# Fetching the MLP-down weight sums two chunks ahead, and moving spill and sum traffic to the GpSimd DMA queue

A Trainium2 kernel in Tile, reviewed for correctness before it was run.

## The reference

~~~python
import jax, jax.numpy as jnp
from jax import lax
import numpy as np
D_MODEL = 2048
BATCH = 1
SEQ = 256
DEPTH = 1
D_RNN = 2048
N_RNN_BLOCKS = 8
RNN_BLOCK = D_RNN // N_RNN_BLOCKS
CONV_WIDTH = 4
LRU_C = 8.0
N_Q_HEADS = 32
N_KV_HEADS = 4
HEAD_DIM = 64
Q_GROUP = N_Q_HEADS // N_KV_HEADS
WINDOW = 128
ATTN_BLOCK = 128
ROPE_THETA = 10000.0
D_FF = 4 * D_MODEL
RMS_EPS = 1e-6
NEG_INF = -1e30
IN_SPLITS = (D_RNN, D_RNN, N_Q_HEADS * HEAD_DIM, N_KV_HEADS * HEAD_DIM, N_KV_HEADS * HEAD_DIM, D_MODEL, D_MODEL)
IN_OFFSETS = tuple(int(o) for o in np.cumsum(IN_SPLITS)[:-1])
D_IN = int(sum(IN_SPLITS))
kernel_name = "hybrid_rglru_swa_sink_gated_block"
def rmsnorm(x, g):
    xf = x.astype(jnp.float32)
    y = xf * lax.rsqrt(jnp.mean(xf * xf, axis=-1, keepdims=True) + RMS_EPS)
    return (y * g.astype(jnp.float32)).astype(x.dtype)
def rope(x, positions):
    half = HEAD_DIM // 2
    inv_freq = ROPE_THETA ** (-jnp.arange(0, HEAD_DIM, 2, dtype=jnp.float32) / HEAD_DIM)
    ang = positions.astype(jnp.float32)[..., None] * inv_freq
    cos = jnp.cos(ang)[:, :, None, :]
    sin = jnp.sin(ang)[:, :, None, :]
    xf = x.astype(jnp.float32)
    x1, x2 = xf[..., :half], xf[..., half:]
    out = jnp.concatenate([x1 * cos - x2 * sin, x2 * cos + x1 * sin], axis=-1)
    return out.astype(x.dtype)
def causal_depthwise_conv(x, w, b):
    S = x.shape[1]
    xp = jnp.pad(x, ((0, 0), (CONV_WIDTH - 1, 0), (0, 0)))
    y = b
    for k in range(CONV_WIDTH):
        y = y + xp[:, k:k + S] * w[k]
    return y
def rg_lru(x, positions, w_a, b_a, w_x, b_x, lam):
    B, S, _ = x.shape
    xf = x.astype(jnp.float32)
    xb = xf.reshape(B, S, N_RNN_BLOCKS, RNN_BLOCK)
    r = jax.nn.sigmoid(jnp.einsum('bsni,nij->bsnj', xb, w_a.astype(jnp.float32)).reshape(B, S, D_RNN) + b_a)
    i = jax.nn.sigmoid(jnp.einsum('bsni,nij->bsnj', xb, w_x.astype(jnp.float32)).reshape(B, S, D_RNN) + b_x)
    log_a = -LRU_C * r * jax.nn.softplus(-lam.astype(jnp.float32))
    a = jnp.exp(log_a)
    mult = jnp.sqrt(-jnp.expm1(2.0 * log_a))
    reset = (positions == 0)[..., None]
    a = jnp.where(reset, 0.0, a)
    mult = jnp.where(reset, 1.0, mult)
    b = mult * (i * xf)
    def combine(left, right):
        a_l, b_l = left
        a_r, b_r = right
        return a_l * a_r, a_r * b_l + b_r
    _, h = lax.associative_scan(combine, (a, b), axis=1)
    return h.astype(x.dtype)
def sliding_window_sink_attention(q, k, v, sinks):
    B, S = q.shape[0], q.shape[1]
    T = ATTN_BLOCK
    NB = S // T
    scale = HEAD_DIM ** -0.5
    qb = q.reshape(B, NB, T, N_KV_HEADS, Q_GROUP, HEAD_DIM) * scale
    kb = k.reshape(B, NB, T, N_KV_HEADS, HEAD_DIM)
    vb = v.reshape(B, NB, T, N_KV_HEADS, HEAD_DIM)
    pad = ((0, 0), (1, 0), (0, 0), (0, 0), (0, 0))
    kk = jnp.concatenate([jnp.pad(kb, pad)[:, :-1], kb], axis=2)
    vv = jnp.concatenate([jnp.pad(vb, pad)[:, :-1], vb], axis=2)
    scores = jnp.einsum('bnqhgd,bnkhd->bnhgqk', qb, kk).astype(jnp.float32)
    qi = jnp.arange(T)[:, None]
    ki = jnp.arange(2 * T)[None, :]
    dist = qi + T - ki
    band = (dist >= 0) & (dist < WINDOW)
    not_pad = (jnp.arange(NB)[:, None, None] > 0) | (ki >= T)[None]
    valid = (band[None] & not_pad)[None, :, None, None]
    scores = jnp.where(valid, scores, NEG_INF)
    sink = sinks.astype(jnp.float32).reshape(N_KV_HEADS, Q_GROUP)[None, None, :, :, None, None]
    m = jnp.maximum(jnp.max(scores, axis=-1, keepdims=True), sink)
    p = jnp.exp(scores - m)
    denom = jnp.sum(p, axis=-1, keepdims=True) + jnp.exp(sink - m)
    probs = (p / denom).astype(v.dtype)
    out = jnp.einsum('bnhgqk,bnkhd->bnqhgd', probs, vv)
    return out.reshape(B, S, N_Q_HEADS * HEAD_DIM)
def setup_inputs(seed: int = 0) -> dict:
    key = jax.random.key(seed)
    ks = jax.random.split(key, 20)
    f32 = jnp.float32
    L = DEPTH
    def nrm(k, shape, scale):
        return jax.random.normal(k, shape, f32) * scale
    def gain(k):
        return 1.0 + 0.05 * jax.random.normal(k, (L, D_MODEL), f32)
    x = jax.random.normal(ks[0], (BATCH, SEQ, D_MODEL), f32)
    positions = jnp.broadcast_to(jnp.arange(SEQ, dtype=jnp.int32)[None, :], (BATCH, SEQ))
    u = jax.random.uniform(ks[9], (L, D_RNN), f32, 0.9, 0.999)
    a0 = u ** (1.0 / LRU_C)
    lru_lambda = jnp.log(a0) - jnp.log1p(-a0)
    return {
        "x": x,
        "positions": positions,
        "norm_mix_pre": gain(ks[1]),
        "w_in": nrm(ks[2], (L, D_MODEL, D_IN), D_MODEL ** -0.5),
        "conv_w": nrm(ks[3], (L, CONV_WIDTH, D_RNN), CONV_WIDTH ** -0.5),
        "conv_b": nrm(ks[4], (L, D_RNN), 0.01),
        "w_rg_a": nrm(ks[5], (L, N_RNN_BLOCKS, RNN_BLOCK, RNN_BLOCK), RNN_BLOCK ** -0.5),
        "b_rg_a": nrm(ks[6], (L, D_RNN), 0.01),
        "w_rg_x": nrm(ks[7], (L, N_RNN_BLOCKS, RNN_BLOCK, RNN_BLOCK), RNN_BLOCK ** -0.5),
        "b_rg_x": nrm(ks[8], (L, D_RNN), 0.01),
        "lru_lambda": lru_lambda,
        "attn_sinks": nrm(ks[10], (L, N_Q_HEADS), 0.5),
        "w_rnn_proj": nrm(ks[11], (L, D_RNN, D_MODEL), D_RNN ** -0.5),
        "w_attn_proj": nrm(ks[12], (L, N_Q_HEADS * HEAD_DIM, D_MODEL), (N_Q_HEADS * HEAD_DIM) ** -0.5),
        "w_out": nrm(ks[13], (L, D_MODEL, D_MODEL), D_MODEL ** -0.5),
        "norm_mix_post": gain(ks[14]),
        "norm_mlp_pre": gain(ks[15]),
        "w_mlp_up": nrm(ks[16], (L, D_MODEL, D_FF), D_MODEL ** -0.5),
        "w_mlp_down": nrm(ks[17], (L, D_FF, D_MODEL), D_FF ** -0.5),
        "norm_mlp_post": gain(ks[18]),
    }
def reference(x, positions, norm_mix_pre, w_in, conv_w, conv_b, w_rg_a, b_rg_a, w_rg_x, b_rg_x, lru_lambda, attn_sinks, w_rnn_proj, w_attn_proj, w_out, norm_mix_post, norm_mlp_pre, w_mlp_up, w_mlp_down, norm_mlp_post):
    B, S, _ = x.shape
    for l in range(DEPTH):
        h = rmsnorm(x, norm_mix_pre[l])
        proj = h @ w_in[l]
        xr, yr, q, k, v, g_rnn, g_attn = jnp.split(proj, IN_OFFSETS, axis=-1)
        xr = causal_depthwise_conv(xr, conv_w[l], conv_b[l])
        xr = rg_lru(xr, positions, w_rg_a[l], b_rg_a[l], w_rg_x[l], b_rg_x[l], lru_lambda[l])
        y_rnn = xr * jax.nn.gelu(yr)
        q = rope(q.reshape(B, S, N_Q_HEADS, HEAD_DIM), positions)
        k = rope(k.reshape(B, S, N_KV_HEADS, HEAD_DIM), positions)
        v = v.reshape(B, S, N_KV_HEADS, HEAD_DIM)
        y_att = sliding_window_sink_attention(q, k, v, attn_sinks[l])
        mix = jax.nn.sigmoid(g_rnn) * (y_rnn @ w_rnn_proj[l]) + jax.nn.sigmoid(g_attn) * (y_att @ w_attn_proj[l])
        x = x + rmsnorm(mix @ w_out[l], norm_mix_post[l])
        h = rmsnorm(x, norm_mlp_pre[l])
        u = jnp.square(jax.nn.relu(h @ w_mlp_up[l]))
        x = x + rmsnorm(u @ w_mlp_down[l], norm_mlp_post[l])
    return x
_drawn_inputs = setup_inputs
def setup_inputs(seed=0):
    import zlib
    import numpy as np
    out = dict(_drawn_inputs(seed))
    spreads = {}
    factors = {'b_rg_a': 40.888, 'b_rg_x': 23.429, 'attn_sinks': 3.938}
    for name, (base, spread) in spreads.items():
        noise = np.random.default_rng([zlib.crc32(name.encode()), seed]).standard_normal(out[name].shape)
        drawn = base * np.exp(spread * noise) if base else spread * noise
        out[name] = __import__('jax').numpy.asarray(drawn.astype(out[name].dtype))
    for name, factor in factors.items():
        out[name] = (out[name] * factor).astype(out[name].dtype)
    return out
~~~

## The kernel before

This version passed the check below.

Parts that the change does not touch are left out, as marked.

~~~python
import numpy as np
import concourse.bass as bass
import concourse.tile as tile
from concourse import mybir
from concourse.masks import make_identity
F32 = mybir.dt.float32
F32R = mybir.dt.float32r
I32 = mybir.dt.int32
AF = mybir.ActivationFunctionType
ALU = mybir.AluOpType
AX = mybir.AxisListType
P = 128
D = 2048
S = 256
TB = 2
KT = 16
NH, NKV, HD = 32, 4, 64
DFF = 8192
EPS = 1e-6
NEG = -1e30
TWO_PI = 6.283185307179586476925286766559
WRAW, WHALF, T2, HELD = 4, 6, 8, 4
SEVEN = (2, 3, 4, 6, 7, 8, 9, 10, 12, 13)
SUMMED = (3, 4, 7, 8, 10, 13)
PAIRS = 16
def two_pi_parts():
# ... lines 27 to 32 left out
    return parts
class Ordered:
    def __init__(self, engine, pin):
        self.engine, self.pin = engine, pin
    def __getattr__(self, name):
        method = getattr(self.engine, name)
        return lambda *args, **kw: self.pin(method(*args, **kw))
class Stream:
    def __init__(self, nc, pool, chunks, room, room_t, sums, wide, summed):
        self.nc, self.pool, self.chunks, self.room, self.room_t = nc, pool, chunks, room, room_t
        self.sums, self.wide, self.summed = sums, wide, summed
        self.t = {}
        self.raw, self.parts = {}, {}
        self.loaded = self.split = 0
        self.pin = lambda i: i
        self.pin_load = lambda i: i
        self.high_rooms, self.raw_rooms, self.highs = {}, {}, {}
        self.at = 0
    def load_to(self, n):
        while self.loaded < min(n, 2 * len(self.chunks)):
            j = self.loaded
            c = slice(j % 2 * 1024, j % 2 * 1024 + 1024)
            if j in self.raw_rooms:
                t = self.raw_rooms.pop(j)
            elif j < 2 * EXTRA or j // 2 in self.wide:
                if j % 2 == 0:
                    self.place = self.room(j)
                t = self.place[:, c]
            else:
                t = self.pool.tile([P, 1024], F32, tag="wraw", bufs=WRAW, name=f"wraw{j}")
            if j % 2 and j // 2 in self.summed:
                self.nc.sync.dma_start(t[:, 0:512], self.summed[j // 2][:, 1536:2048])
                self.nc.sync.dma_start(t[:, 512:1024], self.chunks[j // 2][:, 1536:2048])
            else:
                self.pin_load(self.nc.sync.dma_start(t, self.chunks[j // 2][:, c]))
            self.raw[j] = t
            self.loaded += 1
    def split_to(self, n):
        while self.split < min(n, 2 * len(self.chunks)):
            j = self.split
            if j // 2 in self.sums:
                self.split_sums(j)
                self.split += 2
                self.next_sums()
                continue
            self.load_to(j + 1)
            self.parts[j] = self.two_parts(self.raw.pop(j), j)
            self.split += 1
    def high_to(self, n):
        for j in range(self.split, n):
            if j in self.highs:
                continue
            self.load_to(j + 1)
            self.highs[j] = self.high(self.raw[j], j)
    def high(self, src, j):
        hi = self.high_rooms.pop(j, None)
        if hi is None:
            hi = self.pool.tile([P, 1024], F32R, tag="whi", bufs=WHALF, name=f"whi{j}")
        self.pin(self.nc.scalar.copy(hi, src))
        return hi
    def two_parts(self, src, j):
        hi = self.highs.pop(j) if j in self.highs else self.high(src, j)
        lo = self.pool.tile([P, 1024], F32R, tag="wlo", bufs=WHALF, name=f"wlo{j}")
        self.last_low = self.pin(self.nc.vector.tensor_tensor(lo, src, hi.bitcast(F32), ALU.subtract))
        return hi, lo
    def next_sums(self):
        i = self.split // 2
        while i < len(self.chunks) and i not in self.sums and i < self.split // 2 + 4:
            i += 1
        if i in self.summed and 2 * i not in self.t:
            t = self.t[2 * i] = self.room_t("t", 2 * i)
            self.nc.sync.dma_start(t, self.summed[i][:, 0:1536])
    def split_sums(self, j):
        self.load_to(j + 2)
        v = Ordered(self.nc.vector, lambda i: self.pin(i))
        a, b = self.raw.pop(j), self.raw.pop(j + 1)
        l, r = slice(0, 512), slice(512, 1024)
        given = j // 2 in self.summed
        t = self.t.pop(j) if given else self.room_t("t", j)
        hi, lo = [self.room_t(part, j) for part in ("thi", "tlo")]
        if not given:
            one, two = t[:, 0:1024], t[:, 1024:1536]
            v.tensor_tensor(one.rearrange("p (a b) -> p a b", a=2), b[:, l].unsqueeze(1).to_broadcast([P, 2, 512]),
                            a.rearrange("p (a b) -> p a b", a=2), ALU.add)
            v.tensor_tensor(b[:, l], t[:, l], a[:, r], ALU.add)
            v.tensor_tensor(two, b[:, l], b[:, r], ALU.add)
        ahi, alo = self.two_parts(a, j)
        bhi, blo = self.two_parts(b, j + 1)
        self.pin(self.nc.scalar.copy(hi, t))
        v.tensor_tensor(lo, t, hi.bitcast(F32), ALU.subtract)
        names = ("T1", "T2", "T3", "T4") if given else ("T1", "T3", "T4", "T2")
        parts = {"B11": (ahi[:, l], alo[:, l]), "B22": (ahi[:, r], alo[:, r]), names[3]: (bhi[:, l], blo[:, l]),
                 "B21": (bhi[:, r], blo[:, r])}
        for i, name in enumerate(names[0:3]):
            c = slice(i * 512, i * 512 + 512)
            parts[name] = hi[:, c], lo[:, c]
        self.parts[j] = parts
    def ahead(self, j):
        self.split_to(j + AHEAD)
        more = sum(i in self.wide for i in range(j // 2 + 1, (j + WHALF + WRAW) // 2 + 1))
        self.load_to(max(2 * EXTRA, j + WHALF) + WRAW + (4 if more > 1 else 0))
    def half(self, run_ahead=True):
        j = self.at
        self.at += 1
        if run_ahead:
            self.ahead(j)
        else:
            self.split_to(j + 1)
        return self.parts.pop(j)
    def seven(self):
        j = self.at
        self.at += 2
        self.ahead(j)
        return self.parts.pop(j)
PRIO = 300
WARM = 7
WARM_ON = 4
AHEAD = 6
HELD_LAST = 5
R2_AT = 2
OPEN, OPEN_ROOMS = 6, 4
WARM_NORM = 6
EXTRA = 5
def layer(tc, x, g_cols, pos_t, pos_row, inv_freq, vecs, sinks, gains, w_kv, w_q, w_xy, w_rg, w_g, w_rp, w_ap, w_out,
# ... lines 157 to 161 left out
    const = enter(tc.tile_pool(name="const", bufs=1))
    wpool = enter(tc.tile_pool(name="w", bufs=2))
    big = enter(tc.tile_pool(name="big", bufs=4))
    ctx_b = ExitStack()
    more = ctx_b.enter_context(tc.tile_pool(name="more", bufs=8, side="right"))
    psa = enter(tc.tile_pool(name="psa", bufs=2, space=bass.MemoryType.PSUM))
    pairs = [psa, psa]
    mm = nc.tensor.matmul
    fix = tc.keep_in_program_order
    def ordered(*args, **kw):
        return fix(mm(*args, **kw))
    chunks = [w_kv[i] for i in range(4)]
    for g in range(NKV):
        chunks += [w_g[16 + 4 * g + i] for i in range(4)]
        chunks += [w_q[4 * g + i] for i in range(4)]
    def xy_chunks(m):
        return [w_xy[4 * m + i] for i in range(4)] + [w_xy[16 + 4 * m + i] for i in range(4)]
    for m in range(4):
        chunks += xy_chunks(m)
        if m < 2:
            chunks += [w_ap[8 * m + i] for i in range(8)]
        if m < 3:
            chunks += [w_rg[m]]
    chunks += [w_g[i] for i in range(4)] + [w_rg[3]] + [w_g[4 + i] for i in range(4)]
    for j in range(4):
        if j < 2:
            chunks += [w_g[8 + 4 * j + i] for i in range(4)]
        chunks += [w_rp[4 * j + i] for i in range(4)]
    chunks += [w_out[i] for i in range(16)]
    sums, apart, summed, ahead_work = set(), set(), {}, []
    shelf = enter(tc.tile_pool(name="shelf", bufs=1, space=bass.MemoryType.DRAM))
    for f in range(2):
        chunks += [w_up[32 * f + i] for i in range(32)]
        for n in range(2):
            sums.update(len(chunks) + i for i in SEVEN)
            if (f, n) == (1, 0):
                apart.update(len(chunks) + i for i in SEVEN if i not in SUMMED)
            for i in SUMMED:
                place = shelf.tile([P, 2048], F32, name=f"sums{f}{n}{i}")
                summed[len(chunks) + i] = place
                ahead_work.append((w_dn[(2 * f + n) * PAIRS + i], place))
            chunks += [w_dn[(2 * f + n) * PAIRS + i] for i in range(PAIRS)]
    def unit(name, dt=F32R, pool=None):
        return (pool or more).tile([P, 4, 2, S], dt, tag="U8", name=name)
    def flat(t):
        return t.rearrange("p a b c -> p (a b c)")
    rooms_t, places_t = [], []
    def room_t(part, j):
        if part == "t":
            if len(places_t) < 2:
                places_t.append(flat(unit(f"t{j}", F32, big))[:, 0:1536])
            places_t.append(places_t.pop(0))
            return places_t[-1]
        return rooms_t[0].tile([P, 1536], F32R, tag=part, bufs=2, name=f"{part}{j}")
    place_sum = []
    def sums_ahead():
        for src, dst in ahead_work:
            a, b = place_sum[0]()
            v = Ordered(nc.vector, lambda i: ws.pin(i))
            l, r = slice(0, 512), slice(512, 1024)
            for t, c in ((a, slice(0, 1024)), (b, slice(1024, 2048))):
                nc.sync.dma_start(t, src[:, c])
            yield
            v.tensor_tensor(a[:, l], b[:, l], a[:, l], ALU.add)
            v.tensor_tensor(b[:, l], b[:, l], a[:, r], ALU.add)
            yield
            v.tensor_tensor(a[:, r], a[:, l], a[:, r], ALU.add)
            v.tensor_tensor(b[:, r], a[:, r], b[:, r], ALU.add)
            yield
            for t, c in ((a, slice(0, 1024)), (b, slice(1024, 2048))):
                nc.sync.dma_start(dst[:, c], t)
            done.append(dst)
            yield
    done = []
    ahead_steps = sums_ahead()
    def work_ahead(whole=False):
        if not place_sum:
            return
        n = len(done)
        if whole and at_work[0] % 4 == 0:
            return
        while True:
            next(ahead_steps, None)
            at_work[0] += 1
            if not whole or len(done) > n or len(done) == len(ahead_work):
                return
    at_work = [0]
    def room_raw(j):
        return flat(unit(f"wraw{j}", F32, more if j < 2 * EXTRA else big))
    ws = Stream(nc, wpool, chunks, room_raw, room_t, sums, apart, summed)
    def units(name):
        return [unit(f"{name}{i}", F32R, big) for i in range(4)]
    def bank(pool, name):
        return pool.tile([P, 512], F32, tag=pool.name, name=name)
    waiting = []
    def pump(n=1):
        for _ in range(n):
            while waiting:
                try:
                    next(waiting[0])
                    break
                except StopIteration:
                    waiting.pop(0)
    def pair(name):
        pool = pairs[0]
        pairs.append(pairs.pop(0))
        return pool.tile([P, 2, 2, S], F32, tag="pair" + pool.name, name=name)
    def a_pair(acts, out, then=None, ps=None, blocks=(0, 1), mm=mm):
# ... lines 270 to 272 left out
        for i, (f, half, hi, lo) in enumerate(parts):
# ... lines 274 to 277 left out
            if i % 2:
                pump()
                if i == 1 and rooms_t:
                    work_ahead()
        n = len(parts)
        for i, (f, half, hi, lo) in enumerate(parts):
            for k in range(8):
# ... lines 285 to 300 left out
    def b_step(banks, acts, kt, hi, lo, last, tbs=(0, 1), mm=mm):
        a = acts[kt // 4][:, kt % 4]
        first = kt == 0
        nb = len(banks[tbs[0]])
        for tb in tbs:
            t = slice(tb * P, tb * P + P)
            for n in range(nb):
                mm(banks[tb][n], a[:, 0, t], hi[:, n * 512 : n * 512 + 512], start=first, stop=False)
# ... lines 309 to 315 left out
    def b_pass512(acts, name, banks=None, often=False):
        banks = banks or [[bank(psb, f"{name}{tb}")] for tb in range(TB)]
        for j in range(8):
            hi, lo = ws.half()
            for i in range(2):
                c = slice(i * 512, i * 512 + 512)
                b_step(banks, acts, 2 * j + i, hi[:, c], lo[:, c], 2 * j + i == KT - 1)
            if often or j % 2:
# ... lines 324 to 327 left out
    order = {}
    def transpose_split(nat, dst, tb, q, ps, fix=lambda i: i):
        t = slice(tb * P, tb * P + P)
        for i in range(4):
            k = 4 * q + i
            fix(nc.tensor.transpose(ps[:, i * P : i * P + P], nat[:, k * P : k * P + P], ident))
        p3 = ps.rearrange("p (a b) -> p a b", a=4)
        hi = dst[q][:, :, 0, t]
        i1 = nc.scalar.copy(hi, p3)
        i2 = nc.vector.tensor_tensor(dst[q][:, :, 1, t], p3, hi.bitcast(F32), ALU.subtract)
        order[tb, q] = i1.ins, i2.ins
    ctx1 = ExitStack()
    pa = ctx1.enter_context(tc.tile_pool(name="pa", bufs=1))
    ctx_ps = ExitStack()
    psb = ctx_ps.enter_context(tc.tile_pool(name="psb", bufs=2, space=bass.MemoryType.PSUM))
    psm = ctx_ps.enter_context(tc.tile_pool(name="psm", bufs=2, space=bass.MemoryType.PSUM))
    def t2(name, dt=F32):
        return pa.tile([P, 512], dt, tag="t2", bufs=T2, name=name)
    x_nat = [flat(unit(f"x{tb}", F32)) for tb in range(TB)]
    x_v = x.rearrange("(t p) d -> t p d", p=P)
    def quarter(q):
        return slice(q * 512, q * 512 + 512)
    pin = ws.pin = tc.keep_in_program_order
    eps = const.tile([P, 1], F32, name="eps")
    nc.vector.memset(eps, EPS)
    ones = pa.tile([P, P], F32, name="ones")
    nc.vector.memset(ones, 1.0)
    gcol = const.tile([P, KT], F32, name="gcol")
    pin(nc.scalar.dma_start(gcol, g_cols))
    def load_x(tb, half):
        c = slice(half * 1024, half * 1024 + 1024)
        return pin(nc.sync.dma_start(x_nat[tb][:, c], x_v[tb][:, c]))
    ws.pin_load = pin
    load_x(0, 0)
# ... lines 362 to 366 left out
    ws.load_to(2 * EXTRA + WRAW)
    ws.pin_load = lambda i: i
    ident = const.tile([P, P], F32, name="ident")
    st = const.tile([P, 32], F32, name="st")
    sq = const.tile([P, 4, TB, 4], F32, name="sqs")
# ... lines 372 to 389 left out
    def square(tb, q, v=False):
        c = quarter(q)
        if v:
            pin(nc.vector.scalar_tensor_tensor(t2("j"), x_nat[tb][:, c], 1.0, x_nat[tb][:, c], ALU.mult, ALU.mult,
                                               accum_out=sq[:, 0, tb, q : q + 1]))
        else:
            pin(nc.scalar.activation(t2("j"), x_nat[tb][:, c], AF.Square, accum_out=sq[:, 0, tb, q : q + 1]))
    def turn(key, ps, tiles):
        xT[key] = ps
        for i, (tb, k) in enumerate(tiles):
            pin(nc.tensor.transpose(ps[:, i * P : i * P + P], x_nat[tb][:, k * P : k * P + P], ident))
    def act(k, part, t=slice(0, S)):
        return hT[k // 4][:, k % 4, part, t]
    def quad(tb, q, low):
        t = slice(tb * P, tb * P + P)
        for i in range(4):
            k = 4 * q + i
            src = xT[tb, q][:, i * P : i * P + P]
            if low:
                pin(nc.vector.scalar_tensor_tensor(act(k, 1, t), src, gcol[:, k : k + 1], act(k, 0, t).bitcast(F32),
                                                   ALU.mult, ALU.subtract))
            else:
                pin(nc.scalar.activation(act(k, 0, t), src, AF.Copy, scale=gcol[:, k : k + 1]))
    def both(j, low):
        for i in range(2):
            k = 2 * j + i
            src = xT[j][:, i * S : i * S + S]
            if low:
                pin(nc.vector.scalar_tensor_tensor(act(k, 1), src, gcol[:, k : k + 1], act(k, 0).bitcast(F32),
                                                   ALU.mult, ALU.subtract))
            else:
                pin(nc.scalar.activation(act(k, 0), src, AF.Copy, scale=gcol[:, k : k + 1]))
    held = []
    def split(n):
        ws.split_to(n)
        while len(held) < n:
            held.append(ws.half(False))
    def kv_hi(j, tb, parts=(0, 1)):
        t = slice(tb * P, tb * P + P)
        high = ws.highs[j] if j in ws.highs else held[j][0]
        for part in parts:
            for i in range(2):
# ... lines 432 to 498 left out
    pos_i = pa.tile([P, TB], I32, name="pos_i")
    ifr = pa.tile([P, 32], F32, name="ifr")
    sink = pa.tile([P, NH], F32, name="sink")
    vec = pa.tile([P, 8, KT], F32, name="vec")
# ... lines 503 to 507 left out
    mask1 = pa.tile([P, S], F32, name="mask1")
# ... lines 509 to 514 left out
    def small(name, shape, dt=F32):
        return pa.tile(shape, dt, name=name)
# ... lines 517 to 564 left out
    v_sb = pa.tile([P, TB, 256], F32, name="v_sb")
    kT = pa.tile([P, NKV, S], F32, name="kT")
# ... lines 567 to 580 left out
    def attention(g, banks):
        qT = pa.tile([P, 4, S], F32, tag="qT", bufs=2, name=f"qT{g}")
# ... lines 583 to 591 left out
        for tb in range(TB):
# ... lines 593 to 601 left out
            stat = pa.tile([P, 4, 8], F32, tag="stat", bufs=3, name="stat")
# ... lines 603 to 662 left out
    for g in range(NKV):
        m1.append(pa.tile([P, TB, 512], F32, tag="m1", bufs=4, name=f"m1{g}"))
# ... lines 665 to 700 left out
    GC = 0.044715
    GS = 0.7978845608028654
    def conv(n, xc):
# ... lines 704 to 714 left out
        xs = pa.tile([P, 2, 2, S], F32R, tag="xs", bufs=2, name="xs")
# ... lines 716 to 792 left out
    for m in range(4):
        recur(m)
        if m == 0:
            pump(99)
            place_sum.append(lambda: [pa.tile([P, 1024], F32, tag="qT", bufs=2, name="pre") for i in range(2)])
            ctx_ps.close()
            psg = ctx1.enter_context(tc.tile_pool(name="psg", bufs=2, space=bass.MemoryType.PSUM))
            pairs.append(ctx1.enter_context(tc.tile_pool(name="psa2", bufs=1, space=bass.MemoryType.PSUM)))
# ... lines 801 to 854 left out
    pb = ctx2.enter_context(tc.tile_pool(name="pb", bufs=1))
    psb = ctx2.enter_context(tc.tile_pool(name="psb2", bufs=4, space=bass.MemoryType.PSUM))
    away = ctx2.enter_context(tc.tile_pool(name="away", bufs=1, space=bass.MemoryType.DRAM))
    ctx3 = ExitStack()
    po = ctx3.enter_context(tc.tile_pool(name="po", bufs=1))
    x1 = po.tile([P, TB, D], F32, name="x1")
    og = po.tile([P, TB, D], F32, name="og")
    x1_away = away.tile([TB, P, D], F32, name="x1_away")
    acc_away = away.tile([TB, P, D], F32, name="acc_away")
    h2_away = away.tile([2, P, 2048], F32, name="h2_away")
    for tb in range(TB):
        nc.sync.dma_start(x1[:, tb, :], x_v[tb])
    gp = po.tile([P, D], F32, name="gp")
# ... lines 868 to 870 left out
    def u2(name):
        return pb.tile([P, 512], F32, tag="u2", bufs=4, name=name)
# ... lines 873 to 950 left out
    def finish_1(banks, rest):
        first = ws.at
        j = max(ws.split, first + 2)
        for i in range(2):
            room = flat(unit("uphi"))
            for k in range(2):
                ws.high_rooms[j + 2 * i + k] = room[:, k * 1024 : k * 1024 + 1024]
        ws.split_to(first + 2)
        ws.pin = fix
        ws.high_to(first + 4)
        room = [pair("ptr") for i in range(2)]
        for q in range(4):
            rooms[0, q] = room[q % 2][:, q // 2].rearrange("p a b -> p (a b)")
        for _ in rest(0, 0):
            pass
        fix(squared(1, 0, 0, banks[0][0]))
        fix(scaled(1, 0, 0, banks[0][0]))
        ws.high_to(first + 5)
        fix(nc.scalar.copy(og[:, 0, quarter(2)], banks[0][0]))
        for _ in rest(0, 1):
            pass
        fix(squared(1, 0, 1, banks[0][1]))
        r = root(0)
        next(r)
        fix(scaled(1, 0, 1, banks[0][1]))
        next(r)
        ws.high_to(first + 6)
        fix(nc.scalar.copy(og[:, 0, quarter(3)], banks[0][1]))
        for q in range(4):
            normed(0, q)
        for _ in rest(1, 0):
            pass
        fix(squared(1, 1, 0, banks[1][0]))
        for q, _ in enumerate(rest(1, 1)):
            turn(0, q)
            if q == 3:
                fix(squared(1, 1, 1, banks[1][1]))
            cast(0, q)
            if q < 3:
                rest_of(0, q)
        r = root(1)
        next(r)
        fix(scaled(1, 1, 0, banks[1][0]))
        rest_of(0, 3)
        next(r)
        fix(nc.scalar.copy(og[:, 1, quarter(2)], banks[1][0]))
        for q in range(3):
            normed(1, q)
        ws.pin = lambda i: i
        for i in range(2):
            room = flat(unit("upraw", F32))
            for k in range(2):
                ws.raw_rooms[first + OPEN + 2 * i + k] = room[:, k * 1024 : k * 1024 + 1024]
# ... lines 1004 to 1008 left out
    b_pass1024(mixT, KT, "o1", finish_1)
    highs = [ws.highs[j] if j in ws.highs else ws.parts[j][0] for j in opening]
    front = [pair("ps") for i in range(2)]
    def ahead_of(tb, block, half):
        t = slice(tb * P, tb * P + P)
        hi = highs[2 * block + half]
        dst = front[block // 2][:, block % 2, :, t]
        for k in range(8):
            kt = half * 8 + k
            fix(mm(dst, hi[:, k * P : k * P + P], h2T[kt // 4][:, kt % 4, :, t], start=tb == 0 and kt == 0, stop=False))
    for block in range(3):
        ahead_of(0, block, 0)
    for q in range(4):
        if q == 2:
            fix(nc.scalar.copy(og[:, 1, quarter(3)], held_bank[0]))
        rooms[1, q] = bank(psb, "ptr")
        turn(1, q)
        cast(1, q)
        rest_of(1, q)
        if q == 0:
            fix(scaled(1, 1, 1, held_bank[0]))
            normed(1, 3)
        if q < 3:
            ahead_of(0, q, 1)
    for half in range(2):
        for block in range(3):
            ahead_of(1, block, half)
    v, sc = Ordered(nc.vector, fix), Ordered(nc.scalar, fix)
    def residual():
        for tb in range(TB):
            for q in range(4):
# ... lines 1040 to 1042 left out
                v.scalar_tensor_tensor(x1[:, tb, c], og[:, tb, c], r1[tb], x1[:, tb, c], ALU.mult, ALU.add)
                yield
                sc.activation(og[:, tb, c], x1[:, tb, c], AF.Square, accum_out=sq[:, 2, tb, q : q + 1])
                sc.dma_start(x1_away[tb][:, c], x1[:, tb, c])
        for tb in range(TB):
            yield
            mean = st[:, 8 + 2 * tb : 9 + 2 * tb]
            v.tensor_reduce(mean, sq[:, 2, tb, :], AX.X, ALU.add)
            v.tensor_scalar(mean, mean, 1.0 / D, EPS, ALU.mult, ALU.add)
            v.tensor_scalar(st[:, 16 + tb : 17 + tb], mean, mean, EPS, ALU.mult, ALU.mult)
    waiting.append(residual())
    ws.pin = fix
    parts = [ws.half(False) for j in range(OPEN)]
    ws.high_to(ws.at + 4)
    pump(4)
    u_first = u2("u")
    for i, (hi, lo) in enumerate(parts):
        block, half = divmod(i, 2)
        for k in range(8):
            kt = half * 8 + k
            ordered(front[block // 2][:, block % 2, 1, :], lo[:, k * P : k * P + P], h2T[kt // 4][:, kt % 4, 0, :],
                    start=False, stop=kt == KT - 1)
        if i == 3:
# ... lines 1066 to 1070 left out
    def plain(name, dt=F32R):
        return rooms_t[0].tile([P, 4, 2, S], dt, tag="plain", bufs=(PAIRS - len(SEVEN)) // 2, name=name)
    def evacuate(p, u, dst):
        v.scalar_tensor_tensor(u, u, 0.0, u, ALU.max, ALU.mult)
        if p not in SEVEN:
            sc.copy(dst[:, :, 0, :], wide(u))
            v.tensor_tensor(dst[:, :, 1, :], wide(u), dst[:, :, 0, :].bitcast(F32), ALU.subtract)
            return
        e = u2("e")
# ... lines 1080 to 1082 left out
        v.tensor_tensor(e4[:, 3], e4[:, 2], u4[:, 3], ALU.add)
        for to, of in ((dst[:, :, 0:3], u4[:, 1:4]), (dst[:, :, 3:7], e4)):
            sc.copy(to[:, 0], of)
            v.tensor_tensor(to[:, 1], of, to[:, 0].bitcast(F32), ALU.subtract)
    def product(b, a, w, begun, tail=False):
        for i, (x, y) in enumerate(((0, 0), (0, 1), (1, 0))):
            ordered(b, a[x], w[y], start=not begun and i == 0, stop=tail and i == 2)
    LEFT = {"P1": (0, "B11"), "Q3": (6, "B22"), "P2": (2, "B21"), "P6": (5, "T2"), "Q4": (1, "T4"), "Q5": (4, "T1"),
            "N7": (3, "T3")}
    PLACE = {(0, 0): "Q4", (0, 1): "Cs", (1, 0): "P2", (1, 1): "Q3"}
    def down(f, n, uT, held, order, finish, early):
# ... lines 1094 to 1096 left out
        banks.update((name, bank(psb, f"d{name}")) for name in ("P2", "Q3", "Q4", "Cs"))
        begun = set()
        def step(p, parts, names):
            for name in names:
                at, n2 = name
                b = PLACE[name]
                for i, (hi, lo) in enumerate(parts):
                    t = slice(at * P, at * P + P)
                    c = quarter(n2)
                    a = uT[p][:, i]
                    product(banks[b], (a[:, 0, t], a[:, 1, t]), (hi[:, c], lo[:, c]), b in begun,
                            p == PAIRS - 1 and i == 1)
                    begun.add(b)
        ready = {}
        for p in range(PAIRS - held):
            if p in SEVEN:
                parts = ws.seven()
                for name, (i, w) in LEFT.items():
                    product(banks[name], (uT[p][:, 0, i], uT[p][:, 1, i]), parts[w], name in begun,
                            p == SEVEN[-1] and name in ("P1", "P6", "Q5", "N7"))
                    begun.add(name)
            else:
                for i in range(2):
                    hi, lo = ws.half()
                    for name in order:
                        at, n2 = name
                        b = PLACE[name]
                        t, c = slice(at * P, at * P + P), quarter(n2)
                        a = uT[p][:, i]
                        product(banks[b], (a[:, 0, t], a[:, 1, t]), (hi[:, c], lo[:, c]), b in begun)
                        begun.add(b)
            if p > 1:
                pump()
        parts = [[ws.half(False) for i in range(2)] for p in range(held)]
        for name in ((1, 0), (0, 0), (1, 1), (0, 1)):
            ready[name] = u2("t")
        x = ready[0, 0]
        sc.copy(ready[1, 0], banks["P1"])
        v.tensor_tensor(x, banks["P6"], ready[1, 0], ALU.add)
        v.tensor_tensor(ready[1, 1], banks["Q5"], x, ALU.subtract)
        v.tensor_tensor(x, x, banks["N7"], ALU.subtract)
        v.tensor_tensor(ready[0, 1], ready[1, 1], banks["N7"], ALU.add)
        early(ready)
        ws.split_to(ws.at + 2)
        for name in order:
            for i in range(held):
                step(PAIRS - held + i, parts[i], (name,))
            finish(name, banks[PLACE[name]], ready[name])
        ws.ahead(ws.at - 1)
    for f in range(2):
        uT = {}
        rooms = {}
        full = []
        def then(p, u):
            full.append((p, u))
            if f == 0 and p < R2_AT:
                return
            if f == 0 and p == R2_AT:
                pump(99)
                ctx3.close()
                ctx_b.close()
                rooms_t.append(ctx2.enter_context(tc.tile_pool(name="pc", bufs=1, reuse_waits="tile")))
                place_sum.append(lambda: [rooms_t[0].tile([P, 1536], F32, tag=part, bufs=2, name="pre")[:, 0:1024]
                                          for part in ("thi", "tlo")])
            for q, u in full[:2]:
                if q in SEVEN:
                    uT[q] = rooms_t[0].tile([P, 2, 7, P], F32R, tag="seven", bufs=len(SEVEN), name=f"seven{f}{q}")
                else:
                    i = sum(k not in SEVEN for k in range(q))
                    if i // 2 not in rooms:
                        rooms[i // 2] = plain(f"uT{f}{i // 2}")
                    uT[q] = rooms[i // 2][:, 2 * (i % 2) : 2 * (i % 2) + 2]
                evacuate(q, u, uT[q])
            del full[:2]
        for p in range(PAIRS):
            if f == 0 and p == 0:
                then(0, u_first)
                continue
            u = u2("u")
            if f == 0 and p == 1:
                a_pair(h2T, wide(u), lambda: then(p, u), front[1], (1,), ordered)
            else:
                a_pair(h2T, wide(u), lambda: then(p, u), mm=ordered)
            if f == 0 and p == 6:
                for k in range(2):
                    nc.sync.dma_start(h2_away[k], flat(h2T[2 + k]).bitcast(F32))
        work_ahead(True)
        place_sum_now = place_sum.pop()
        order = [(1, 1), (1, 0), (0, 0), (0, 1)]
        if f == 0:
            for n in range(2):
                def finish(name, b, t):
                    tb, i = name
                    c = quarter(2 * n + i)
                    v.tensor_tensor(t, b, t, ALU.add)
                    sc.dma_start(acc_away[tb][:, c], t)
                def again(ready):
                    if n == 1:
                        places_t.clear()
                        for k in range(2):
                            h2T[2 + k] = unit(f"h2again{k}", F32R, big)
                            for half in range(2):
                                c = slice(half * 1024, half * 1024 + 1024)
                                nc.sync.dma_start(flat(h2T[2 + k]).bitcast(F32)[:, c], h2_away[k][:, c])
                down(f, n, uT, 2, order, finish, again)
            place_sum.append(place_sum_now)
            continue
        def back(t, src):
            for half in range(2):
                c = slice(half * 1024, half * 1024 + 1024)
                fix(nc.sync.dma_start(t[:, c], src[:, c]))
                yield
        def back_acc(n):
            acc.append(unit(f"acc{n}", F32, big).rearrange("p a b c -> p (a b c)").rearrange("p (t d) -> p t d", t=TB))
            for tb in range(TB):
                fix(nc.sync.dma_start(acc[n][:, tb], acc_away[tb][:, n * 1024 : n * 1024 + 1024]))
                yield
        def back_x1():
            g = [u2("g") for k in range(2)]
            for k in range(2):
                fix(nc.sync.dma_start(g[k], gains[3][quarter(k)].partition_broadcast(P)))
            yield
            for tb in range(TB):
                for k in range(2):
                    yield
                    c = quarter(k)
                    v.tensor_tensor(acc[0][:, tb, c], acc[0][:, tb, c], g[k], ALU.mult)
            for tb in range(TB):
                x1.append(flat(plain(f"x1{tb}", F32)))
                yield from back(x1[tb], x1_away[tb])
        acc = []
        waiting.append(back_acc(0))
        g3 = []
        def early(ready):
# ... lines 1231 to 1234 left out
            g = wpool.tile([P, 1024], F32, tag="wraw", bufs=WRAW, name="g3")
            nc.sync.dma_start(g, gains[3][1024:2048].partition_broadcast(P))
            g3.append(g)
        def away_with(tb, q):
            c = quarter(q)
            g = acc[0][:, tb, c] if q < 2 else last[tb, q - 2]
            v.scalar_tensor_tensor(x1[tb][:, c], g, r3[tb], x1[tb][:, c], ALU.mult, ALU.add)
            (nc.scalar if q % 2 else nc.sync).dma_start(o_v[tb][:, c], x1[tb][:, c])
        def finish(name, b, t):
            tb, i = name
# ... lines 1245 to 1247 left out
            if n == 0:
                sc.activation(t, a, AF.Square, accum_out=sq[:, 3, tb, q : q + 1])
                return
            if not spare:
                spare.append(flat(unit("spare", F32, big)))
            sc.activation(spare[0][:, quarter(q)], a, AF.Square, accum_out=sq[:, 3, tb, q : q + 1])
            v.tensor_tensor(t, a, g3[0][:, quarter(i)], ALU.mult)
            last[tb, i] = t
            if i == 1:
                r, root = [st[:, 12 + 2 * tb + k : 13 + 2 * tb + k] for k in range(2)]
                v.tensor_reduce(r, sq[:, 3, tb, :], AX.X, ALU.add)
                sc.activation(root, r, AF.Sqrt, bias=st[:, 16 + tb : 17 + tb], scale=1.0 / D)
                if tb:
                    away_with(0, 3)
                v.reciprocal(r, root)
                r3.append(r)
            for q in [(), (0,), (1, 2), (0, 1, 2, 3)][2 * tb + i]:
                away_with(tb if i else 0, q)
        n = 0
        down(f, n, uT, 2, order, finish, early)
# ... lines 1268 to 1276 left out
def lay_out(inp):
# ... lines 1278 to 1285 left out
    def per_channel(v):
        return v.reshape(KT, P).T
    g = lambda name: np.asarray(inp[name])[0]
    w_in = g("w_in")
    xr, yr, q, kv, gg = np.split(w_in, (2048, 4096, 6144, 6656), axis=1)
    rg = np.stack([g("w_rg_a"), g("w_rg_x")])
    rg = rg.reshape(2, 4, 2, 2, P, 256).transpose(1, 4, 2, 0, 3, 5)
# ... lines 1293 to 1296 left out
    def down(w):
        t = b_type(w, 1024).reshape(2, PAIRS, P, 4, 512)
        for i in SEVEN:
            t[:, i] = t[:, i][:, :, [0, 3, 1, 2]]
# ... lines 1301 to 1322 left out
def kernel(**inputs):
# ... lines 1324 to 1327 left out
    args = [nc.dram_tensor(n, a.shape, mybir.dt.from_np(a.dtype), kind="ExternalInput").ap()
            for n, a in arrays.items()]
    args.append(nc.dram_tensor("out_0", (S, D), F32, kind="ExternalOutput").ap())
# ... lines 1331 to 1335 left out
~~~

## The change

The seven-product chunks of the down projection each need a 1536-wide buffer `t`, either loaded from the DRAM shelf or computed on the spot. The change reserves the buffers of the next two such chunks ahead of time, primes them at the end of each up projection, and starts shelf loads early so that splitting does not wait on them. It also moves the sum-ahead traffic and the h2 and partial-output spills from the sync and scalar queues to the GpSimd queue, leaving sync to the weight stream. The sum-ahead steps get one more step of distance between load and use, and their vector work is kept in program order.

~~~diff
--- before.py
+++ after.py
@@ -95,21 +95,21 @@
         lo = self.pool.tile([P, 1024], F32R, tag="wlo", bufs=WHALF, name=f"wlo{j}")
         self.last_low = self.pin(self.nc.vector.tensor_tensor(lo, src, hi.bitcast(F32), ALU.subtract))
         return hi, lo
     def next_sums(self):
-        i = self.split // 2
-        while i < len(self.chunks) and i not in self.sums and i < self.split // 2 + 4:
-            i += 1
-        if i in self.summed and 2 * i not in self.t:
-            t = self.t[2 * i] = self.room_t("t", 2 * i)
-            self.nc.sync.dma_start(t, self.summed[i][:, 0:1536])
+        after = sorted(i for i in self.sums if self.split // 2 <= i < self.sums_end)[0:2]
+        for i in after:
+            if i not in self.t:
+                self.t[i] = self.room_t("t", i)
+                if i in self.summed:
+                    self.nc.gpsimd.dma_start(self.t[i], self.summed[i][:, 0:1536])
     def split_sums(self, j):
         self.load_to(j + 2)
         v = Ordered(self.nc.vector, lambda i: self.pin(i))
         a, b = self.raw.pop(j), self.raw.pop(j + 1)
         l, r = slice(0, 512), slice(512, 1024)
         given = j // 2 in self.summed
-        t = self.t.pop(j) if given else self.room_t("t", j)
+        t = self.t.pop(j // 2)
         hi, lo = [self.room_t(part, j) for part in ("thi", "tlo")]
         if not given:
             one, two = t[:, 0:1024], t[:, 1024:1536]
             v.tensor_tensor(one.rearrange("p (a b) -> p a b", a=2), b[:, l].unsqueeze(1).to_broadcast([P, 2, 512]),
@@ -187,12 +187,13 @@
         if j < 2:
             chunks += [w_g[8 + 4 * j + i] for i in range(4)]
         chunks += [w_rp[4 * j + i] for i in range(4)]
     chunks += [w_out[i] for i in range(16)]
-    sums, apart, summed, ahead_work = set(), set(), {}, []
+    sums, apart, summed, ahead_work, downs = set(), set(), {}, [], []
     shelf = enter(tc.tile_pool(name="shelf", bufs=1, space=bass.MemoryType.DRAM))
     for f in range(2):
         chunks += [w_up[32 * f + i] for i in range(32)]
+        downs.append(len(chunks))
         for n in range(2):
             sums.update(len(chunks) + i for i in SEVEN)
             if (f, n) == (1, 0):
                 apart.update(len(chunks) + i for i in SEVEN if i not in SUMMED)
@@ -214,23 +215,23 @@
             return places_t[-1]
         return rooms_t[0].tile([P, 1536], F32R, tag=part, bufs=2, name=f"{part}{j}")
     place_sum = []
     def sums_ahead():
+        v = Ordered(nc.vector, fix)
+        l, r = slice(0, 512), slice(512, 1024)
         for src, dst in ahead_work:
             a, b = place_sum[0]()
-            v = Ordered(nc.vector, lambda i: ws.pin(i))
-            l, r = slice(0, 512), slice(512, 1024)
             for t, c in ((a, slice(0, 1024)), (b, slice(1024, 2048))):
-                nc.sync.dma_start(t, src[:, c])
+                nc.gpsimd.dma_start(t, src[:, c])
+            yield
             yield
             v.tensor_tensor(a[:, l], b[:, l], a[:, l], ALU.add)
             v.tensor_tensor(b[:, l], b[:, l], a[:, r], ALU.add)
             yield
             v.tensor_tensor(a[:, r], a[:, l], a[:, r], ALU.add)
             v.tensor_tensor(b[:, r], a[:, r], b[:, r], ALU.add)
-            yield
             for t, c in ((a, slice(0, 1024)), (b, slice(1024, 2048))):
-                nc.sync.dma_start(dst[:, c], t)
+                nc.gpsimd.dma_start(dst[:, c], t)
             done.append(dst)
             yield
     done = []
     ahead_steps = sums_ahead()
@@ -1148,8 +1149,11 @@
         rooms = {}
         full = []
         def then(p, u):
             full.append((p, u))
+            if p == PAIRS - 1:
+                ws.sums_end = downs[f] + 2 * PAIRS
+                ws.next_sums()
             if f == 0 and p < R2_AT:
                 return
             if f == 0 and p == R2_AT:
                 pump(99)
@@ -1178,9 +1182,9 @@
             else:
                 a_pair(h2T, wide(u), lambda: then(p, u), mm=ordered)
             if f == 0 and p == 6:
                 for k in range(2):
-                    nc.sync.dma_start(h2_away[k], flat(h2T[2 + k]).bitcast(F32))
+                    nc.gpsimd.dma_start(h2_away[k], flat(h2T[2 + k]).bitcast(F32))
         work_ahead(True)
         place_sum_now = place_sum.pop()
         order = [(1, 1), (1, 0), (0, 0), (0, 1)]
         if f == 0:
@@ -1188,17 +1192,17 @@
                 def finish(name, b, t):
                     tb, i = name
                     c = quarter(2 * n + i)
                     v.tensor_tensor(t, b, t, ALU.add)
-                    sc.dma_start(acc_away[tb][:, c], t)
+                    nc.gpsimd.dma_start(acc_away[tb][:, c], t)
                 def again(ready):
                     if n == 1:
                         places_t.clear()
                         for k in range(2):
                             h2T[2 + k] = unit(f"h2again{k}", F32R, big)
                             for half in range(2):
                                 c = slice(half * 1024, half * 1024 + 1024)
-                                nc.sync.dma_start(flat(h2T[2 + k]).bitcast(F32)[:, c], h2_away[k][:, c])
+                                nc.gpsimd.dma_start(flat(h2T[2 + k]).bitcast(F32)[:, c], h2_away[k][:, c])
                 down(f, n, uT, 2, order, finish, again)
             place_sum.append(place_sum_now)
             continue
         def back(t, src):
~~~

## The check

The check is the build for the chip, then a run in the instruction-level simulator with its race detector on. The run must end, and the outputs must be finite and agree with the reference within bounds. The ways it can end:

A. it passes
B. a data race: two accesses to the same memory (SBUF, PSUM or DRAM) that nothing orders, a PSUM bank conflict among them
C. a semaphore race: a wait that different increments can meet, or an increment or clear that is not ordered with a wait and can change what the wait sees
D. deadlock or hang: instructions wait on each other for ever, whether the build finds the cycle, the simulator stops, or the run times out
E. NaN or inf turns up in an output or on the way
F. wrong values: finite, but they differ from the reference by more than the check allows
G. a read of memory that was never written or still holds another tile's data, or an access out of bounds
H. the build refuses the kernel: no space, an operand or instruction that the hardware rules do not allow, or a check of the builder such as low-precision accumulation
I. the chip stops the program with an error

## The review, before the run

**Buffers `t`, the place of least trust.** `room_t("t", …)` hands out at most two places. When fewer than two exist it appends a new one, then runs `places_t.append(places_t.pop(0))` and returns `places_t[-1]`. By hand:
- call 1: `[A]`, rotated to `[A]`, returns A
- call 2: `[A, B]`, rotated to `[B, A]`, returns A again
- call 3: `[A, B]`, returns B; from here it alternates

Before the change the repeat was harmless. Chunk 2 filled and drained A inside `split_sums`, and only then did `next_sums` load chunk 3 into A. The dependency tracker turned that into a wait.

Now `next_sums` reserves two at once, `[0:2]`. Primed from `then(15)`, with d = `downs[f]`, it should see d+2 and d+3:
- `t[d+2]` = A, with no load, since 2 is not in `SUMMED`
- `t[d+3]` = A, with a DMA of `summed[d+3]` into it
- `split_sums` for d+2 then writes its own sums into A, ordered after the DMA, and drains them
- the following `next_sums` finds d+3 already in `self.t` and does not reload it; d+4 gets B
- `split_sums` for d+3 pops A with `given` true and runs `scalar.copy(hi, t)` on the sums of chunk 2

Chunk 2 stores T1, T3, T4 in its thirds and chunk 3 reads them as T1, T2, T3. Both the weights and the roles are therefore wrong. Every access is ordered and every byte is written, so neither the race detector nor the uninitialised-read check objects.

`places_t.clear()` in `again` repeats this for f = 1. Two of the 32 pairs feeding columns 0–1023 get three wrong factors out of seven. That is an error of tens of percent before the final norm, far above rounding.

**Priming time.** `self.t.pop(j // 2)` needs the entry to exist. If `a_pair` takes its halves with the default `ws.half()`, the last half of pair 15 has j = 2d−1. It calls `split_to(2d+5)`, which reaches half 2d+4, and that is chunk d+2. This would come before `then(15)` and raise a KeyError while building. The lines that gather `parts` are not shown, so this remains a real second possibility.

**Later rotation.** From call 3 on, places alternate and at most two are live. After d+3 is split, d+4 holds B and d+6 takes A, which is free. The pair d+18, d+19 is fetched after chunk 13 of n = 0, because `sums_end` is d+32. This is safe.

**`sums_end`.** It stops f = 0 from reserving f = 1 rooms before `places_t.clear()`. Safe.

**Shelf contents.** `sums_ahead` still yields four times per item, so `at_work[0] % 4` keeps its meaning. The store is now traced one step earlier. Chunk 3's sums are among the first items, so the earlier load does not outrun its producer. Safe.

**GpSimd DMAs.** The operands of the h2 and partial-output spills are F32, or F32R bitcast to F32, so those have no cast. The Trainium skill's DMA page says the three issuers share the same 16 engines. The spills go through pool tiles in DRAM, so tracked dependencies order `acc_away` and `h2_away` against their readers. Safe.

**Slots of `big`.** A waits for a slot of h2T to be released after pair 15's matmuls. Loads queued earlier on GpSimd do not depend on that, and later stores may wait without a cycle. In f = 1, A, B, `acc0` and one raw room fill four slots. Deadlock is unlikely.

**Pinning.** `Ordered(nc.vector, fix)` now also pins sums in phases where `ws.pin` may be the identity. It adds order only, and each pinned instruction waits on loads issued earlier. Low risk.

**PSUM.** Banks and start/stop flags are untouched.

Chances: A 4%, B 1%, C 1%, D 5%, E 1%, F 68%, G 3%, H 16%, I 1%.

Forecast: F

## The result

The version gave wrong values.

~~~text
output 0 (1, 256, 2048): relative error 1.974e-01 (under 2e-2 is asked for); farthest at (0, 58, 850): 3.4508872032165527 for 0.5480523705482483
~~~

## The repair

A later version passed the same check. Against the failing version:

~~~diff
--- before.py
+++ after.py
@@ -205,19 +205,20 @@
     def unit(name, dt=F32R, pool=None):
         return (pool or more).tile([P, 4, 2, S], dt, tag="U8", name=name)
     def flat(t):
         return t.rearrange("p a b c -> p (a b c)")
     rooms_t, places_t = [], []
     def room_t(part, j):
         if part == "t":
             if len(places_t) < 2:
                 places_t.append(flat(unit(f"t{j}", F32, big))[:, 0:1536])
-            places_t.append(places_t.pop(0))
+            else:
+                places_t.append(places_t.pop(0))
             return places_t[-1]
         return rooms_t[0].tile([P, 1536], F32R, tag=part, bufs=2, name=f"{part}{j}")
     place_sum = []
     def sums_ahead():
         v = Ordered(nc.vector, fix)
         l, r = slice(0, 512), slice(512, 1024)
         for src, dst in ahead_work:
             a, b = place_sum[0]()
             for t, c in ((a, slice(0, 1024)), (b, slice(1024, 2048))):
~~~

## Why

**The fault.** It sits in four lines of `room_t` that the change did not touch:

~~~python
if len(places_t) < 2:
    places_t.append(flat(unit(f"t{j}", F32, big))[:, 0:1536])
places_t.append(places_t.pop(0))
return places_t[-1]
~~~

The rotation also runs on a call that has just appended. Call 1 makes `[A]` and returns A. Call 2 makes `[A, B]`, rotates to `[B, A]` and returns A again. Only from call 3 on do the places alternate.

**Why it did no harm before.** The room of the first seven-product chunk was taken inside `split_sums` and used up there. `next_sums` asked for the next room only afterwards. The repeat of A cost a wait.

**What the change made of it.** `next_sums` now reserves `[0:2]` together, primed at the end of each up projection. With d = `downs[f]`, the first two entries of `SEVEN` are 2 and 3.

1. `self.t[d+2]` becomes A. Chunk 2 is not in `SUMMED`, so nothing is loaded.
2. `self.t[d+3]` becomes A as well, and `nc.gpsimd.dma_start` loads chunk 3's sums into it.
3. `split_sums` for d+2 computes its own T1, T3, T4 into A, over the loaded sums.
4. The next `next_sums` finds d+3 in `self.t` and does not load it again; d+4 gets B.
5. `split_sums` for d+3 takes A with `given` true and reads the thirds as T1, T2, T3.

So in chunk 3 the weights of `"Q5"`, `"P6"` and `"N7"` are chunk 2's T1, T3 and T4. `places_t.clear()` in `again` empties the list, so f = 1 repeats the sequence.

**From there to the message.** Both wrong chunks belong to n = 0, columns 0–1023. The banks P6, Q5 and N7 enter `ready[0, 0]`, `ready[0, 1]` and `ready[1, 1]`. `ready[1, 0]` is a copy of P1 and stays clean until the row norm. The farthest element, row 58 and column 850, lies in block (0, 1), which is one of the three. Tile orders every write and read of A and every byte is written, so the run ends with finite values.

**The repair.** Its only change is the `else:` before the rotation. Call 1 now returns A, call 2 returns B, and call 3 returns A, which d+2 has drained by then. At most two rooms are live, so the places no longer collide, after `clear()` too. This cures the fault. The GpSimd queues, the moved `yield` and the new pinning remain in the version that passed, so they did not cause the error.

**Not settled.** The size 1.974e-01 is not derived here, and one printed element does not prove the whole pattern of wrong blocks.

## On a chip

A chip would give the same kind of wrong result, with no error to announce it: both table entries name the same buffer, and correct ordering only makes the overwrite reliable. This rests on the code; no chip run is shown.

## The review in hindsight

The review was right in cause and letter. What decided it was running `room_t` by hand over its first calls ("call 2: `[A, B]`, rotated to `[B, A]`, returns A again") and then setting that beside the new `[0:2]` reservation. It also saw why the old order of calls hid the repeat, and that `places_t.clear()` brings it back for f = 1.

Two details in passing were wrong: the store in `sums_ahead` is still traced in the fourth step of each item, not one step earlier, and d+18 gets its room after chunk 12, not 13. Neither touches the forecast. Two points were looser. The size was asserted ("an error of tens of percent before the final norm") without working it out. The wrong part was given only as columns 0–1023, although the printed `LEFT` table and the `ready` sums narrow it: T1, T2 and T3 feed only Q5, P6 and N7, which leaves block (1, 0) clean before the norm.

The KeyError suspicion was fair, since the lines that gather `parts` in `a_pair` are left out. The run ended, so the priming did come before the first `self.t.pop(j // 2)`.

## What to carry to other kernels

When a change raises the number of buffers reserved ahead from one to two, write out the first few returns of whatever hands them out, from the empty state and after every reset. A rotation like this one, which also runs on a fresh append, gives the first buffer twice. Here that was harmless while the first chunk was drained before the next room was asked for, and an overwrite once two rooms were held together. Automatic dependency tracking orders two owners of one buffer but does not notice that there are two. Here neither the build nor the race detector reported it; the hand trace and the comparison with the reference did.
